# A change to a kernel

A Trainium2 kernel in raw Bass. Each change is traced through the code before it is run; then its result is given, and at the end why.

## The inputs

From the reference program:

~~~python
D_MODEL = 1024
BATCH = 1
SEQ = 256
DEPTH = 1
N_META = 16
SSD_EXPAND = 2
D_INNER = SSD_EXPAND * D_MODEL
SSD_HEADDIM = 64
SSD_HEADS = D_INNER // SSD_HEADDIM
SSD_GROUPS = 4
SSD_HPG = SSD_HEADS // SSD_GROUPS
D_STATE = 128
CONV_K = 4
CONV_DIM = D_INNER + 2 * SSD_GROUPS * D_STATE
CHUNK = 256
DT_MIN = 1e-3
DT_MAX = 1e-1
MLA_HEADS = 16
QK_NOPE = 64
QK_ROPE = 32
V_HEAD = 64
Q_LORA = 384
KV_LORA = 256
ROPE_THETA = 10000.0
Q_BLOCK = 128
N_EXPERTS = 32
TOP_K = 4
D_EXPERT = D_MODEL
SWIGLU_ALPHA = 1.702
SWIGLU_LIMIT = 7.0
MOE_BLOCK = 256
EPS = 1e-5
MLA_EPS = 1e-6
IN_SPLITS = [
    D_INNER,
    D_INNER + CONV_DIM,
    D_INNER + CONV_DIM + SSD_HEADS,
    D_INNER + CONV_DIM + SSD_HEADS + Q_LORA,
    D_INNER + CONV_DIM + SSD_HEADS + Q_LORA + KV_LORA + QK_ROPE,
]
IN_COLS = IN_SPLITS[-1] + 2 * D_MODEL
kernel_name = "meta_ssd_mla_gated_moe_block"
~~~

The reference program's inputs, by name, type and shape:

~~~text
x: float32 [1, 256, 1024]
meta_tokens: float32 [16, 1024]
norm_mix: float32 [1, 1024]
w_in: float32 [1, 1024, 7872]
conv_w: float32 [1, 4, 3072]
conv_b: float32 [1, 3072]
dt_bias: float32 [1, 32]
a_log: float32 [1, 32]
d_skip: float32 [1, 32]
ssd_norm: float32 [1, 2048]
w_ssd_out: float32 [1, 2048, 1024]
q_norm: float32 [1, 384]
w_uq: float32 [1, 384, 1536]
kv_norm: float32 [1, 256]
w_ukv: float32 [1, 256, 2048]
w_o: float32 [1, 1024, 1024]
w_out: float32 [1, 1024, 1024]
norm_ffn: float32 [1, 1024]
w_router: float32 [1, 1024, 32]
b_router: float32 [1, 32]
w_mlp1: float32 [1, 32, 1024, 2048]
b_mlp1: float32 [1, 32, 2048]
w_mlp2: float32 [1, 32, 1024, 1024]
b_mlp2: float32 [1, 32, 1024]
norm_final: float32 [1024]
~~~

## The kernel

This version passes the check below. Parts that the changes do not touch are left out, as marked.

~~~python
import concourse.bass as bass
from concourse import mybir
from contextlib import ExitStack
F32 = mybir.dt.float32
F32R = mybir.dt.float32r
I32 = mybir.dt.int32
U32 = mybir.dt.uint32
ALU = mybir.AluOpType
ACT = mybir.ActivationFunctionType
AX = mybir.AxisListType
P = 128
D = 1024
KD = D // P
NMETA, SEQ = 16, 256
# ... lines 15 to 25 left out
QH = NOPE + ROPE
QL, KVL = 384, 256
KQ, KKV = QL // P, KVL // P
E = 32
TOPK = 4
DE = 1024
SLOTS = 64
EPS, MLA_EPS = 1e-5, 1e-6
ALPHA, LIMIT = 1.702, 7.0
NEG = -1.0e30
# ... lines 36 to 67 left out
def meta_ssd_mla_moe(nc, x, meta, slabs, vecs, rows, w1, b1, w2, b2, out):
    ctx = ExitStack()
    with ctx:
# ... lines 71 to 92 left out
        iota_slot = sb("iota_slot", SLOTS)
# ... lines 94 to 98 left out
        bank = [ctx.enter_context(nc.psum_tensor(f"bank{i}", [P, 512], F32)) for i in range(8)]
        def w(at, n):
            return work[:, at:at + n]
        def sm(at, n):
            return small[:, at:at + n]
        def v(name, i=0, n=None):
            a, b = VEC[name]
            return vec[:, a + i:(b if n is None else a + i + n)]
# ... lines 107 to 163 left out
        nfin = [w(19968, 512), w(25032, 512)]
# ... lines 165 to 172 left out
        ob = w(6144, 512)
        scat = w(6656, SEQ)
        scat_last = w(13312, SEQ)
        actT_last = xgT
        hotw = w(6912, 256).rearrange("p (b i s) -> p b i s", b=2, i=2)
        hot = w(24832, 128).rearrange("p (b s) -> p b s", b=2)
        bsel = w(24960, SLOTS)
        pw = w(25024, 2)
# ... lines 181 to 186 stand in the diff
        dtv, dta, dt = sm(16, 96), sm(112, 96), sm(208, 96)
        dA, As = sm(304, 96), sm(400, 96)
        AT = sm(496, 256)
        negA = sm(752, 32)
        rmax, nmax = sm(784, 2), sm(786, 4).rearrange("p (i b) -> p i b", i=2)
        rsum = sm(790, 4).rearrange("p (i b) -> p i b", i=2)
        rinv = sm(794, 2)
        kr = w(R + 6912, 192).rearrange("p (i b r) -> p i b r", i=4, b=NB)
        wTs = sm(208, 256)
        lg = sm(16, 64).rearrange("p (b e) -> p b e", b=2)
        mx8 = sm(80, 16).rearrange("p (b e) -> p b e", b=2)
        idxf = sm(96, 16).rearrange("p (b e) -> p b e", b=2)
        e4 = sm(112, 8).rearrange("p (b e) -> p b e", b=2)
        nm4, s4, r4 = sm(120, 2), sm(122, 2), sm(124, 2)
        mask = sm(496, 64).rearrange("p (b e) -> p b e", b=2)
        rsn = sm(564, 2)
        ssh4 = sm(560, 4).rearrange("p (b n) -> p b n", b=2)
        PW = sm(624, 132).rearrange("p (i e) -> p i e", i=4)
# ... lines 205 to 210 stand in the diff
        slab_in = [sem(f"slab_in{i}") for i in range(3)]
        hn_hi_ready, hn_lo_ready, hi_ready, lo_ready = sem("hn_hi_ready"), sem("hn_lo_ready"), sem("hi_ready"), sem("lo_ready")
        so_half, attn_hi_ready, y2_hi_ready, y2_lo_ready = sem("so_half"), sem("attn_hi_ready"), sem("y2_hi_ready"), sem("y2_lo_ready")
        xres_in, rows_in, bias_in = sem("xres_in"), sem("rows_in"), sem("bias_in")
# ... lines 215 to 240 left out
        wout_done, h1_ready, h1_squared, xn_ready = sem("wout_done"), sem("h1_ready"), sem("h1_squared"), sem("xn_ready")
        h1_kept, wr_ready = sem("h1_kept"), sem("wr_ready")
        xn_trans, xnT_ready, xn_scaled = sem("xn_trans"), sem("xnT_ready"), sem("xn_scaled")
        rsn_ready, mask_ready, w_trans = sem("rsn_ready"), sem("mask_ready"), sem("w_trans")
# ... lines 245 to 257 stand in the diff
        UNITS += [("cv", c) for c in range(8)] + [("q", i) for i in range(8)] + [("v", i) for i in range(6)]
        UNITS += [("cv", 8 + c) for c in range(NX)] + [("z", c) for c in range(NX)] + [("g", c) for c in range(16)]
        U = {key: u for u, key in enumerate(UNITS)}
        def slab(name):
# ... lines 262 to 292 left out
        def _(sp):
            sp.dma_start(xtok[NMETA:P, 0, :], x[0:P - NMETA, :]).then_inc(x_in[0], 16)
            sp.dma_start(xtok[0:NMETA, 0, :], meta).then_inc(x_in[0], 16)
            sp.dma_start(vec[:, :], vecs).then_inc(vec_in, 16)
            sp.dma_start(xtok[:, 1, :], x[P - NMETA:2 * P - NMETA, :]).then_inc(x_in[1], 16)
            sp.dma_start(xtok[0:TAIL, 2, :], x[2 * P - NMETA:SEQ, :]).then_inc(x_in[2], 16)
            def first_expert(s, free):
                sp.wait_ge(*free)
                for k, (ks, _) in enumerate(W1_AT):
                    if ks == s:
                        sp.dma_start(w1_sb[k], w1[k * P:(k + 1) * P, :]).then_inc(w1_in[k], 16)
                for j, (js, _) in enumerate(W2_AT):
                    if js == s:
                        sp.dma_start(w2_sb[j], w2[2 * j * P:2 * (j + 1) * P, :].rearrange("(j p) n -> p j n", j=2)).then_inc(w2_in[j], 16)
            def load_w1(e, k, odd):
                buf, arrival = (w1_odd, w1_odd_in) if odd else (w1_sb, w1_in)
                sp.dma_start(buf[k], w1[bass.ds(e * D + k * P, P), :]).then_inc(arrival[k], 16)
            for i, (name, n) in enumerate(SLABS):
                s = SLOT_OF[name]
                turn = NEIGHBOURS[s].index(name)
                if turn:
                    sp.wait_ge(*used[NEIGHBOURS[s][turn - 1]])
                sp.dma_start(slab(name), slabs[:, OFF[i]:OFF[i] + n]).then_inc(slab_in[s], 16)
# ... lines 316 to 318 left out
                elif name == "so3":
                    sp.wait_ge(yn_ready, NX)
                    load_w1(1, 1, True)
            TURN = 11
            def load_up(e, t, odd):
                for k in range(KD):
                    if k < KD - 1:
                        sp.wait_ge(up_used, (t - 2) * (KD - 1) + k + 1)
                    else:
                        sp.wait_ge(up_done, t - 1)
                    load_w1(e, k, odd)
            def load_down(e, t):
                for j in range(len(W2_AT)):
                    if j < len(W2_AT) - 1:
                        sp.wait_ge(down_used, (t - 1) * (len(W2_AT) - 1) + j + 1)
                    else:
                        sp.wait_ge(down_done, t)
                    sp.dma_start(w2_sb[j], w2[bass.ds(e * DE + 2 * j * P, 2 * P), :].rearrange("(j p) n -> p j n", j=2)).then_inc(w2_in[j], 16)
# ... lines 337 to 344 left out
            sp.wait_ge(xn_ready, 4)
            load_w1(1, 6, True)
            sp.wait_ge(h1_squared, 4)
            sp.wait_ge(h1_kept, 1)
            load_w1(1, 7, True)
            load_up(2, 2, 0)
            with sp.Fori(0, TURN) as i:
# ... lines 352 to 360 left out
            sp.wait_ge(count_ready, 1)
            cm = sp.value_load(cmax_i[0:1, 0:1], min_val=0, max_val=SEQ)
            with sp.If(cm > SLOTS):
                with sp.Fori(1, SEQ // SLOTS) as r:
# ... lines 365 to 367 left out
                    with sp.Fori(0, E // 2 - 1) as i:
                        for odd in (0, 1):
                            e = 2 * i + odd
                            load_up(e + 2, r * E + e + 2, odd)
# ... lines 372 to 379 stand in the diff
            steps = 0
            def link(ins):
                nonlocal steps
                steps += 1
                ins.then_inc(pool_step, 1)
                pool.wait_ge(pool_step, steps)
# ... lines 386 to 388 left out
            pool.memset(sm(0, 16), 0.0)
# ... lines 390 to 393 left out
            pool.tensor_tensor(ident2[:, :], ident[:, 0:E + 1], ident[:, E:2 * E + 1], ALU.add)
# ... lines 395 to 401 left out
            link(pool.iota(iota_slot[:, :], pattern=[[1, SLOTS]], base=0, channel_multiplier=0,
# ... lines 403 to 405 left out
            for c in range(NX):
                pool.wait_ge(proj_read, U["z", c] + 1)
                link(pool.tensor_scalar(ztanh[:, c % 2, :], ztanh[:, c % 2, :], 1.0, None, ALU.add))
# ... lines 409 to 421 left out
            for n in range(2):
                pool.dma_start(b2all[SLOTS + n * E:SLOTS + (n + 1) * E, :], b2[:, n * 512:(n + 1) * 512]).then_inc(bias_in, 16)
# ... lines 424 to 427 left out
            pool.dma_start(nf, rows[:, 0:D]).then_inc(rows_in, 16)
            for n in range(2):
                pool.dma_start(nfin[n], rows[:, D + n * 512:D + (n + 1) * 512]).then_inc(rows_in, 16)
# ... lines 431 to 433 left out
            for b in range(2):
                for n in range(2):
                    half = slice(n * 512, (n + 1) * 512)
                    pool.wait_ge(h1_ready, 2 * b + n + 1)
                    pool.tensor_tensor(xn[:, b, half], h1[:, b, half], nf[:, half], ALU.mult).then_inc(xn_ready, 1)
# ... lines 439 to 444 stand in the diff
            for b in ORDER:
                n = BLOCKS[b][1]
                a.wait_ge(x_in[b], 16 if b else 32)
                a.activation(junk[0:n, b, :], xtok[0:n, b, :], ACT.Square, accum_out=ssx[0:n, b:b + 1]).then_inc(x_squared, 1)
# ... lines 449 to 452 left out
            def hn_hi_of(i):
                a.wait_ge(hnN_ready, i + 1)
                a.activation(hn_hi[:, 4 * i:4 * i + 4, :], hnN[:, 4 * i:4 * i + 4, :], ACT.Copy).then_inc(hn_hi_ready, 1)
            def hi_of(p):
# ... lines 457 to 459 left out
                a.activation(split[p % NSPLIT][:, 0], piece(p), ACT.Copy).then_inc(hi_ready, 1)
            for i, b in enumerate(ORDER):
# ... lines 462 to 464 left out
                a.activation(junk2[0:n, b * KVL:(b + 1) * KVL], ps[0:n, HEADS_S:HEADS_S + KVL], ACT.Square,
                             scale=rsx[0:n, b:b + 1], accum_out=ssk[0:n, b:b + 1])
                a.activation(mid[0:n, b, :], ps[0:n, 0:DKV], ACT.Copy, scale=rsx[0:n, b:b + 1]).then_inc(proj_read, 1)
# ... lines 468 to 473 left out
            for b in range(2):
                ps = unit("qa", b + 1)
                a.activation(junk2[:, 768 + b * QL:768 + (b + 1) * QL], ps[:, 0:QL], ACT.Square,
                             scale=rsxq[:, b:b + 1], accum_out=ssq[:, b:b + 1])
                a.activation(qa[:, b, :], ps[:, 0:QL], ACT.Copy, scale=rsxq[:, b:b + 1]).then_inc(proj_read, 1)
            def conv_in(c):
# ... lines 480 to 484 left out
                a.activation(xraw[:, c % 2, 3:3 + L], ps[:, 0:L], ACT.Copy)
# ... lines 486 to 489 left out
                a.activation(conv[:, c % 3, :], ps[:, 0:L], ACT.Identity, scale=v("conv_w", 4 * c + 3, 1),
                             bias=v("conv_b", c, 1)).then_inc(proj_read, 1)
# ... lines 492 to 503 left out
            a.activation(dt[:, :], dta[:, :], ACT.Exp, scale=-1.0).then_inc(act_step, 1)
            a.activation(negA[:, :], v("a_log"), ACT.Exp).then_inc(act_step, 1)
            a.wait_ge(act_step, 2)
            a.activation(dta[:, :], dt[:, :], ACT.Ln, bias=1.0).then_inc(dt_ln, 1)
            a.wait_ge(latent_trans, 1)
            a.activation(kTh[NOPE:P, 0, :], bank[7][NOPE:P, 0:L], ACT.Copy).then_inc(kpeT_ready, 1)
            a.activation(kTh[0:NOPE, 1, :], bank[7][0:NOPE, 0:L], ACT.Copy).then_inc(kpeT_ready, 1)
# ... lines 511 to 517 left out
            for i in range(8):
                ps = unit("q", i)
                b, part = i % 2, i // 2
                a.activation(q_sb[:, b, part * QL:(part + 1) * QL], ps[:, 0:QL], ACT.Copy,
                             scale=float(QH) ** -0.5).then_inc(proj_read, 1)
            a.wait_ge(cum_read, 1)
            a.activation(AT_hi[:, :], AT[:, :], ACT.Copy).then_inc(AT_hi_ready, 1)
            a.wait_ge(dA_ready, 1)
            for i in range(6):
                ps = unit("v", i)
                n = BLOCKS[i // 2][1]
                a.activation(V[0:n, i // 2, (i % 2) * 512:(i % 2 + 1) * 512], ps[0:n, :], ACT.Copy).then_inc(proj_read, 1)
                if i in (2, 4):
                    hi_of(8 + i // 2 - 1)
            def k_pair(i):
                a.wait_ge(k_done, i + 1)
                a.activation(kTh[0:NOPE, 0, :], bank[6][0:NOPE, 0:L], ACT.Copy).then_inc(kT_ready, 1)
                a.activation(kTh[NOPE:P, 1, :], bank[6][NOPE:P, 0:L], ACT.Copy).then_inc(kT_ready, 1)
            def exp_head(h):
                a.wait_ge(scores_read, h + 1)
                a.activation(probs[:, h % 2, 0, 0:L - P], probs[:, h % 2, 0, 0:L - P], ACT.Exp,
                             bias=nmax[:, h % 2, 0:1], accum_out=rsum[:, h % 2, 0:1])
                a.activation(probs[:, h % 2, 1, :], probs[:, h % 2, 1, :], ACT.Exp,
                             bias=nmax[:, h % 2, 1:2], accum_out=rsum[:, h % 2, 1:2]).then_inc(exp_done, 1)
            k_pair(0)
            exp_head(0)
            for h in range(MH):
# ... lines 545 to 550 left out
                if h and h % 2 == 0:
                    a.wait_ge(pv_done, h // 2)
                    a.activation(attn_hi[:, h // 2 - 1, :], bank[3][:, 0:SEQ], ACT.Copy).then_inc(attn_hi_ready, 1)
# ... lines 554 to 556 left out
                a.activation(pT[:, h % 2, 0:3 * P], bank[4][:, 0:3 * P], ACT.Copy).then_inc(pTa_ready, 1)
            tanh_of(8 + MH - 1)
            a.wait_ge(pv_done, KD)
            a.activation(attn_hi[:, KD - 1, :], bank[3][:, 0:SEQ], ACT.Copy).then_inc(attn_hi_ready, 1)
            def diff2_of(c):
# ... lines 562 to 564 left out
                for b, (lo, at) in enumerate(DECAY_AT):
                    col = b * HEADS_S + 2 * c + 1
                    last = a.activation(decay[:, c % 2, 1, at:at + SEQ - lo], bank[4][:, lo:SEQ], ACT.Relu,
                                        scale=-1.0, bias=As[:, col:col + 1])
                last.then_inc(diff2_ready, 1)
            def exp_decay(c):
# ... lines 571 to 573 left out
                a.activation(decay[:, c % 2, 1, :], decay[:, c % 2, 1, :], ACT.Exp, scale=-1.0).then_inc(decay_exp, 1)
            def squares_of(c):
# ... lines 576 to 578 left out
                a.activation(ysq[:, c % 4, :], y2T[:, c, :], ACT.Square, scale=0.5).then_inc(ysq_ready, 1)
# ... lines 580 to 582 left out
            def z_of(c):
# ... lines 584 to 586 left out
                a.activation(ztanh[:, c % 2, :], ps[:, 0:SEQ], ACT.Tanh, scale=0.5)
                a.activation(zcopy[:, c % 2, :], ps[:, 0:SEQ], ACT.Copy).then_inc(proj_read, 1)
# ... lines 589 to 599 left out
            for u in range(PSO - PG):
# ... lines 601 to 603 left out
                if stage == 3:
                    a.wait_ge(yn_ready, CHUNKS_PER_GROUP * (g + 1))
                    for c in range(CHUNKS_PER_GROUP * g, CHUNKS_PER_GROUP * (g + 1)):
                        a.activation(y2_hi[c], y2T[:, c, :], ACT.Copy).then_inc(y2_hi_ready, 1)
                if u < 16:
                    ps = unit("g", u)
                    a.activation(gt[:, u, :], ps[:, 0:SEQ], ACT.Tanh, scale=0.5).then_inc(proj_read, 1)
            for p in range(PSO + 2, len(PIECES)):
                hi_of(p)
            def square_half(b, n):
# ... lines 614 to 616 left out
                a.activation(hsq[:, n, :], h1[:, b, n * 512:(n + 1) * 512], ACT.Square,
                             accum_out=ssh4[:, b, n:n + 1]).then_inc(h1_squared, 1)
            def xn_copy(b, n):
                a.wait_ge(xn_trans, 2 * b + n + 1)
                a.activation(xnT[:, b, 4 * n:4 * n + 4, :].rearrange("p k t -> p (k t)"), bank[2 * b + n][:, :],
                             ACT.Copy).then_inc(xnT_ready, 1)
            def top_weights(b):
                a.wait_ge(top_ready, b + 1)
                a.activation(e4[:, b, :], mx8[:, b, 0:TOPK], ACT.Exp, bias=nm4[:, b:b + 1],
                             accum_out=s4[:, b:b + 1]).then_inc(top_exp, 1)
# ... lines 627 to 636 left out
            def gathered(n):
                a.wait_ge(gather_done, n)
                a.activation(xg[:, :], bank[7][:, :], ACT.Copy).then_inc(xg_ready, 1)
            def gatheredT(n):
                a.wait_ge(xg_trans, n)
                a.activation(xgT[:, :, :].rearrange("p j t -> p (j t)"), bank[7][:, :], ACT.Copy).then_inc(xgT_ready, 1)
            def expert_round(r):
                t0 = r * E
                def sig_of(t):
                    a.wait_ge(glu_ready, t + 1)
                    a.activation(act[:, :], glu[:, :], ACT.Tanh, scale=0.5 * ALPHA).then_inc(sig_ready, 1)
                def actT_of(t, actT=actT):
                    a.wait_ge(act_trans, t + 1)
                    a.activation(actT[:, :, :].rearrange("p j t -> p (j t)"), bank[7][:, :], ACT.Copy,
                                 scale=0.5).then_inc(actT_ready, 1)
                def ob_of(t, at=6):
                    a.wait_ge(down_done, t + 1)
                    a.activation(ob[:, :], bank[at][:, :], ACT.Copy).then_inc(ob_ready, 1)
                def step(t, gathers, routing):
                    actT_of(t)
                    if routing:
                        a.wait_ge(w_trans, 1)
                        a.activation(wTs[:, :], bank[7][:, 0:SEQ], ACT.Copy).then_inc(wT_ready, 1)
                    if gathers:
                        gathered(t + 3)
                        gatheredT(t + 3)
                    sig_of(t + 1)
                    if not gathers:
                        actT_of(t + 1, actT_last)
                    ob_of(t)
# ... lines 667 to 670 left out
                sig_of(t0)
                step(t0, True, r is FIRST)
                with a.Fori(1, E - 2) as e:
                    step(t0 + e, True, False)
# ... lines 675 to 681 stand in the diff
            expert_round(FIRST)
# ... lines 683 to 702 stand in the diff
            def link(ins):
                nonlocal steps
                steps += 1
                ins.then_inc(dve_step, 1)
                d.wait_ge(dve_step, steps)
            def rsqrt_guess(y, val):
                yi = y.bitcast(I32)
                link(d.tensor_scalar(yi, val.bitcast(I32), 1, None, ALU.logical_shift_right))
                link(d.tensor_scalar(yi, yi, -1.0, 1597463007.0, ALU.mult, ALU.add))
            def newton(y, val, tmp):
                link(d.tensor_tensor(tmp, y, y, ALU.mult))
                link(d.scalar_tensor_tensor(tmp, val, -0.5, tmp, ALU.mult, ALU.mult))
                link(d.scalar_tensor_tensor(y, tmp, 1.5, y, ALU.add, ALU.mult))
            def rsqrt(y, val, tmp, done=None):
                rsqrt_guess(y, val)
                for _ in range(2):
                    newton(y, val, tmp)
                link(d.tensor_tensor(tmp, y, y, ALU.mult))
                link(d.scalar_tensor_tensor(tmp, val, -0.5, tmp, ALU.mult, ALU.mult))
                last = d.scalar_tensor_tensor(y, tmp, 1.5, y, ALU.add, ALU.mult)
                if done is None:
# ... lines 724 to 726 left out
            def rsqrt_col(y, half, done):
                tmp = nrt[0:y.shape[0], 0:1]
                yi = y.bitcast(I32)
                link(d.tensor_scalar(yi, half.bitcast(I32), 1, None, ALU.logical_shift_right))
                link(d.tensor_scalar(yi, yi, -1.0, -554214945.0, ALU.mult, ALU.add))
                for i in range(3):
                    link(d.scalar_tensor_tensor(tmp, y, half, y, ALU.mult, ALU.mult))
                    last = d.scalar_tensor_tensor(y, tmp, -1.5, y, ALU.add, ALU.mult)
# ... lines 735 to 737 left out
            def rstd_col(y, src, n, eps, done):
                link(d.tensor_scalar(src, src, 0.5 / n, 0.5 * eps, ALU.mult, ALU.add))
                rsqrt_col(y, src, done)
            def rstd(dst, src, n, eps, done=None):
                cols = src.shape[1]
                link(d.tensor_scalar(src, src, 1.0 / n, eps, ALU.mult, ALU.add))
                rsqrt(dst, src, nrt[:, 0:cols], done)
            d.wait_ge(vec_in, 16)
            for i in range(6):
# ... lines 747 to 751 left out
                if i % 2:
                    d.wait_ge(x_squared, i // 2 + 1)
                    rstd_col(rsx[0:n, b:b + 1], ssx[0:n, b:b + 1], D, EPS, rsx_ready)
# ... lines 755 to 772 left out
            rstd(rsk, ssk, KVL, MLA_EPS)
# ... lines 774 to 784 left out
            for at in (KVL + ROPE, KVL + 2 * ROPE):
                d.tensor_tensor(ckk[:, :, at:at + 16], kr[:, 0], kr[:, 1], ALU.subtract)
                d.tensor_tensor(ckk[:, :, at + 16:at + ROPE], kr[:, 2], kr[:, 3], ALU.add)
            dt3 = dtv.rearrange("p (b h) -> p b h", b=NB)
            link(d.tensor_tensor(dt3, mid[:, :, 0:HEADS_S], v("dt_bias").unsqueeze(1).to_broadcast([P, NB, HEADS_S]), ALU.add))
# ... lines 790 to 793 left out
            rstd(rsq, ssq, QL, MLA_EPS)
# ... lines 795 to 797 left out
            def conv_of(c):
                d.wait_ge(proj_read, U["cv", c] + 1)
                dst, src = conv[:, c % 3, :], xraw[:, c % 2, :]
                for j in (0, 1):
                    link(d.scalar_tensor_tensor(dst, src[:, j:j + L], v("conv_w", 4 * c + j, 1), dst, ALU.mult, ALU.add))
                d.scalar_tensor_tensor(dst, src[:, 2:2 + L], v("conv_w", 4 * c + 2, 1), dst, ALU.mult,
                                       ALU.add).then_inc(conv_done, 1)
# ... lines 805 to 877 left out
            def max_head(h):
# ... lines 879 to 881 left out
                d.tensor_tensor_reduce(out=probs[:, h % 2, 0, 0:L - P], in0=bank[2][:, 0:L - P], in1=keymask[:, P:L],
                                       scale=1.0, scalar=NEG, op0=ALU.add, op1=ALU.max, accum_out=rmax[:, 0:1])
                link(d.tensor_tensor_reduce(out=probs[:, h % 2, 1, :], in0=bank[2][:, L - P:2 * L - P], in1=keymask[:, :],
                                            scale=1.0, scalar=NEG, op0=ALU.add, op1=ALU.max, accum_out=rmax[:, 1:2]))
# ... lines 886 to 935 left out
            def var_group(g):
                d.wait_ge(gsum_done, CHUNKS_PER_GROUP // 2 * (g + 1))
                d.tensor_scalar(var_g[:, g * SEQ:(g + 1) * SEQ], bank[7][:, 0:SEQ], 1.0 / 512, EPS, ALU.mult,
                                ALU.add).then_inc(gsum_read, 1)
            def ysum_of(c):
                d.wait_ge(ysq_ready, c + 1)
                d.tensor_tensor(ysq[:, c % 4 - 1, :], ysq[:, c % 4 - 1, :], ysq[:, c % 4, :], ALU.add).then_inc(ysum_ready, 1)
# ... lines 943 to 946 left out
            for c in range(NX):
# ... lines 948 to 957 left out
                d.scalar_tensor_tensor(yv, xT[:, c, NMETA:L], v("d_skip", c, 1), bank[3 + 2 * (c % 2)][:, 0:SEQ], ALU.mult,
                                       ALU.add).then_inc(ssdy_read, 1)
# ... lines 960 to 973 left out
            for u in range(PSO - PG):
# ... lines 975 to 979 left out
                if stage is not None:
                    val, rs, tmp = (t[:, g * SEQ:(g + 1) * SEQ] for t in (var_g, rstd_g, tmp_g))
# ... lines 982 to 994 left out
            for m in range(KD):
# ... lines 996 to 1000 left out
                d.tensor_tensor(mT[:, m, :], mT[:, m, :], mtmp[:, m % 2, :], ALU.add).then_inc(merged, 1)
            d.wait_ge(xres_in, 32)
            def residual_half(b, n):
                d.wait_ge(wout_done, 2 * b + n + 1)
                half = slice(n * 512, (n + 1) * 512)
                d.scalar_tensor_tensor(h1[:, b, half], bank[4 + 2 * n + b][:, :], 0.5, xres[:, b, half], ALU.mult,
                                       ALU.add).then_inc(h1_ready, 1)
# ... lines 1008 to 1014 left out
            def top4(b):
# ... lines 1016 to 1023 left out
                d.tensor_reduce(mask[:, b, :], chosen[:, b, :, :].rearrange("p j e -> p e j"), AX.X, ALU.add).then_inc(mask_ready, 1)
                d.tensor_scalar(nm4[:, b:b + 1], mx8[:, b, 0:1], -1.0, None, ALU.mult).then_inc(top_ready, 1)
            def weights(b):
# ... lines 1027 to 1031 left out
                link(d.tensor_reduce(PW[:, 2 + b, 0:E], chosen[:, b, :, :].rearrange("p j e -> p e j"), AX.X, ALU.add))
# ... lines 1033 to 1047 left out
            link(d.tensor_scalar(PW[:, 0:2, 0:E], PW[:, 0:2, 0:E], -1.0, None, ALU.add))
            def routing():
# ... lines 1050 to 1054 left out
                d.tensor_copy(wpad[:, :, SLOTS:P].rearrange("p b (n e) -> p b n e", n=2),
# ... lines 1056 to 1058 left out
            def expert_round(r, first):
                t0 = r * E
                def link_at(n):
                    def link(ins):
                        nonlocal n
                        n = n + 1
                        ins.then_inc(moe_step, 1)
                        d.wait_ge(moe_step, n)
# ... lines 1067 to 1070 left out
                def pick(e, link, gathers):
                    again(hot_ready, t0 + e)
                    link(d.tensor_copy(pw[:, :], PW[:, 0:2, bass.ds(e, 1)].rearrange("p i o -> p (i o)")))
                    if gathers is not None:
# ... lines 1075 to 1077 left out
                def select(e):
                    d.tensor_copy(bsel[:, :], ident2[:, bass.ds(e, 1)].to_broadcast([P, SLOTS])).then_inc(bsel_ready, 1)
                def swiglu(t, e, link, more):
# ... lines 1081 to 1094 left out
                    link(d.scalar_tensor_tensor(lin[:, :], lin[:, :], 1.0, glu[:, :], ALU.add, ALU.mult))
                    d.wait_ge(sig_ready, t + 1)
                    d.scalar_tensor_tensor(act[:, :], act[:, :], 1.0, lin[:, :], ALU.add, ALU.mult).then_inc(act_ready, 1)
                def weighted_hot(t, e, link):
# ... lines 1099 to 1101 left out
                    for b in range(2):
                        last = d.tensor_scalar(hotw[:, b, :, :], iota_slot[:, :].unsqueeze(1).to_broadcast([P, 2, SLOTS]),
                                               pww[:, b:b + 1], pww[:, 2 + b:3 + b], ALU.is_equal, ALU.mult)
                    last.then_inc(hotw_ready, 1)
                def scat_of(t, last):
                    d.wait_ge(scat_trans, t + 1)
                    if last:
                        d.tensor_copy(scat_last[:, :], bank[5][:, 0:SEQ]).then_inc(scat_ready, 1)
                    else:
                        d.tensor_copy(scat[:, :], bank[6][:, 0:SEQ]).then_inc(scat_ready, 1)
                def step(t, e, n, more, picks):
                    link = link_at(n)
                    swiglu(t, e, link, more)
                    weighted_hot(t, e, link)
                    if picks:
                        pick(e + 2, link, t + 2)
                    scat_of(t, not more)
# ... lines 1119 to 1126 left out
                    select(0)
                    pick(1, link_at(n0 + 1), t0 + 1)
                step(t0, 0, n0 + 2, True, True)
                with d.Fori(1, E - 2) as e:
# ... lines 1131 to 1136 stand in the diff
                with d.Fori(1, SEQ // SLOTS) as r:
# ... lines 1138 to 1156 stand in the diff
                return pe.matmul(o, lhsT, rhs, start=start, stop=stop)
            def take(name):
                pe.wait_ge(*arrived(name))
                return slab(name)
            def split_mm(o, p, hi, lo, start, stop):
                pe.wait_ge(lo_ready, p + 1)
                ws = split[p % NSPLIT]
                for k in range(KD):
                    mm(o, ws[:, 0, k, :], hi(k), start and k == 0, False)
                    mm(o, ws[:, 0, k, :], lo(k), False, False)
                    last = mm(o, ws[:, 1, k, :], hi(k), False, stop and k == KD - 1)
# ... lines 1168 to 1182 left out
            for i, b in enumerate(ORDER):
# ... lines 1184 to 1188 left out
                for k in range(KD):
                    last = mm(ps[0:n, 0:DKV], hnT[:, k, t0:t0 + n], wsl[:, k, :], k == 0, k == KD - 1)
                last.then_inc(proj_done, 1)
                if i == 1:
                    pe.wait_ge(rsx_ready, 3)
                    for c, (s0, m) in enumerate(BLOCKS):
                        mm(bank[6][:, s0:s0 + m], rsx[0:m, c:c + 1].to_broadcast([m, P]), ident[0:m, 0:m])
                    mm(bank[7][:, 0:2], shifted[:, P:2 * P], rsx[:, 0:2], True, False)
                    mm(bank[7][:, 0:2], shifted[0:NMETA, 0:P], rsx[0:NMETA, 1:3], False, True).then_inc(rsx_spread, 1)
            wsl = take("qa").rearrange("p (k n) -> p k n", k=KD)
            for b in (1, 2):
                ps = unit("qa", b)
                for k in range(KD):
                    last = mm(ps[:, 0:QL], hnT[:, k, NMETA + (b - 1) * P:NMETA + b * P], wsl[:, k, :], k == 0, k == KD - 1)
# ... lines 1203 to 1225 left out
            for i in range(4):
                o = bank[2][i * HEADS_S:(i + 1) * HEADS_S, :]
                mm(o[:, 0:SEQ], dAb[0], tri[:, NMETA:L], True, False)
                mm(o[:, P - NMETA:SEQ], dAb[1], tri[:, 0:P + NMETA], False, False)
                mm(o[:, SEQ - TAIL:SEQ], dAb[2][0:TAIL, :], tri[0:TAIL, 0:TAIL], False, True)
            for b, (_, n) in enumerate(BLOCKS):
                o = bank[3][0:n, b * HEADS_S:(b + 1) * HEADS_S]
                for i in range(b):
                    mm(o, ones[:, 0:n], dAb[i], i == 0, False)
                last = mm(o, tri[0:n, 0:n], dAb[b][0:n, :], b == 0, True)
            last.then_inc(cum_done, 1)
            def chunk_products():
                pe.wait_ge(conv_fin, 8)
                pe.wait_ge(kpeT_ready, 2)
                for g in range(GROUPS):
                    ps = bank[4 + g]
                    for (t0, n), (lo, at) in zip(BLOCKS, DECAY_AT):
                        last = mm(ps[0:n, at:at + SEQ - lo], BT[:, g, t0:t0 + n], CT[:, g, lo:SEQ])
                    last.then_inc(cb_done, 1)
            for half in range(2):
                wsl = take(f"uq{half}").rearrange("p (k n) -> p k n", k=KQ)
                for i in range(4 * half, 4 * half + 4):
                    b, part = i % 2, (i // 2) % 2
                    ps = unit("q", i)
                    for k in range(KQ):
                        last = mm(ps[:, 0:QL], qaT[:, k, b * P:(b + 1) * P], wsl[:, k, part * QL:(part + 1) * QL],
# ... lines 1252 to 1276 left out
            def scores_head(h):
# ... lines 1278 to 1282 left out
                mm(bank[2][:, L - P:2 * L - P], qTh[:, h % 2, P:SEQ], kTh[:, h % 2, :]).then_inc(scores_done, 1)
# ... lines 1284 to 1324 left out
            def acum_of(c):
# ... lines 1326 to 1328 left out
                for j in range(2):
                    half = slice(j * 2 * E, (j + 1) * 2 * E)
# ... lines 1331 to 1339 left out
            def gsum_of(i):
# ... lines 1341 to 1343 left out
                mm(bank[7][:, 0:SEQ], ones[:, :], ysq[:, i % 2 * 2, :], i % 2 == 0, i % 2 == 1).then_inc(gsum_done, 1)
# ... lines 1345 to 1351 left out
            for c in range(NX):
# ... lines 1353 to 1366 left out
                for b, ((_, n), (lo, at)) in enumerate(zip(BLOCKS, DECAY_AT)):
                    for j in range(2):
                        last = mm(bank[3 + 2 * (c % 2)][j * VH:(j + 1) * VH, lo:SEQ], xdt[0:n, c % 2, b, j * VH:(j + 1) * VH],
# ... lines 1370 to 1394 left out
            def wout_unit(b, n, ks):
                for k in ks:
# ... lines 1397 to 1400 left out
                    last = mm(bank[4 + 2 * n + b][:, :], mT[:, k, b * P:(b + 1) * P], wout[n][:, k, :], k == 0, k == KD - 1)
# ... lines 1402 to 1408 left out
            def logits(b, n):
# ... lines 1410 to 1412 left out
                for k in range(4 * n, 4 * n + 4):
                    last = mm(bank[4 + b][:, 0:E], xnT[:, b, k, :], v("w_router", k * E, E), k == 0, k == KD - 1)
# ... lines 1415 to 1428 left out
            def keep_h1(b, n):
                return mm(bank[2 * b + n][:, :], ident[:, :], h1[:, b, n * 512:(n + 1) * 512], True, False)
# ... lines 1431 to 1435 left out
            mm(bank[6][:, 0:E], tri[:, 0:P], mask[:, 0, :])
            mm(bank[6][:, E:2 * E], ones[:, :], mask[:, 0, :], True, False)
            pe.wait_ge(mask_ready, 2)
            mm(bank[6][:, E:2 * E], tri[:, 0:P], mask[:, 1, :], False, True).then_inc(pos_done, 1)
            mm(bank[5][:, 0:E], ones[:, :], mask[:, 0, :], True, False)
            mm(bank[5][:, 0:E], ones[:, :], mask[:, 1, :], False, True).then_inc(pos_done, 1)
# ... lines 1442 to 1448 left out
            def down_bias():
                pe.wait_ge(wT_ready, 1)
                pe.wait_ge(bias_in, 64)
                for b in range(2):
                    for n in range(2):
                        rows = slice(SLOTS + n * E, SLOTS + (n + 1) * E)
                        mm(bank[2 * b + n][:, :], wTs[rows, b * P:(b + 1) * P], b2all[rows, :], False, False)
            def gather(t):
                pe.wait_ge(hot_ready, t + 1)
                for b in range(2):
                    for j in range(2):
                        last = mm(bank[7][j * SLOTS:(j + 1) * SLOTS, :], hot[:, b, :], xn[:, b, j * 512:(j + 1) * 512], b == 0, b == 1)
# ... lines 1461 to 1464 left out
                    last = pe.transpose(bank[7][:, j * P:(j + 1) * P], xg[:, j * P:(j + 1) * P], ident[:, :])
                last.then_inc(xg_trans, 1)
            def act_transposes(t):
                pe.wait_ge(act_ready, t + 1)
# ... lines 1469 to 1483 stand in the diff
                    last = pe.transpose(bank[to][:, b * P:(b + 1) * P], hotw[:, b, :, :].rearrange("p i s -> p (i s)"), ident[:, :])
                last.then_inc(scat_trans, 1)
            def up_bias(t):
                pe.wait_ge(bsel_ready, t + 1)
                for j in range(2):
                    for i in range(2):
                        mm(bank[4 + i][j * SLOTS:(j + 1) * SLOTS, :], bsel[i * E:(i + 1) * E, :],
                           b1all[i * E:(i + 1) * E, j * 512:(j + 1) * 512], True, False)
            def up(t, pair, odd, between):
                pe.wait_ge(xgT_ready, t + 1)
                weights, arrival = (w1_odd, w1_odd_in) if odd else (w1_sb, w1_in)
                for k in range(KD):
                    between(k)
                    pe.wait_ge(arrival[k], 16 * (pair + 1))
                    for i in range(2):
                        for j in range(2):
                            last = mm(bank[4 + i][j * SLOTS:(j + 1) * SLOTS, :],
                                      xgT[:, k % 4, (k // 4) * SLOTS:(k // 4 + 1) * SLOTS],
# ... lines 1502 to 1504 left out
                last.then_inc(up_done, 1)
            def down(t, to=6, actT=actT, between=None):
                pe.wait_ge(actT_ready, t + 1)
# ... lines 1508 to 1514 stand in the diff
                    for j in range(2):
                        last = mm(bank[to][j * SLOTS:(j + 1) * SLOTS, :], actT[:, k % 4, (k // 4) * SLOTS:(k // 4 + 1) * SLOTS],
                                  w2_sb[k // 2][:, k % 2, j * 512:(j + 1) * 512], k == 0, k == KD - 1)
                    if k % 2 and k < KD - 1:
                        last.then_inc(down_used, 1)
                last.then_inc(down_done, 1)
            def expert_round(r):
                t0, pair0 = r * E, r * (E // 2)
                def step(t, pair, odd, gathers, scatters, routing):
                    def between(k):
                        if k == 2:
# ... lines 1526 to 1532 stand in the diff
                        elif k == 6 and gathers:
                            pe.wait_ge(actT_ready, t + 1)
                            if routing:
                                pe.wait_ge(wT_ready, 1)
                            gather(t + 2)
                    pe.wait_ge(up_read, t + 1)
                    up_bias(t + 1)
                    up(t + 1, pair, odd, between)
                    if gathers:
                        gather_trans(t + 2)
                    if routing:
                        down_bias()
                    if gathers:
                        down(t)
                    else:
                        pe.wait_ge(scat_ready, t + 1)
                        down(t, between=lambda: last_transposes(t + 1))
# ... lines 1550 to 1557 left out
                if r is not FIRST:
                    pe.wait_ge(ob_ready, t0)
                    pe.wait_ge(up_read, t0)
                    pe.wait_ge(scat_ready, t0)
                else:
                    pe.wait_ge(bias_in, 64)
                    pe.wait_ge(count_ready, 1)
                up_bias(t0)
# ... lines 1566 to 1572 stand in the diff
                step(t0 + E - 3, pair0 + E // 2 - 1, 0, True, True, False)
                step(t0 + E - 2, pair0 + E // 2 - 1, 1, False, True, False)
                if r is FIRST:
# ... lines 1576 to 1581 stand in the diff
            expert_round(FIRST)
# ... lines 1583 to 1591 stand in the diff
    def rows(a):
        return a.reshape(-1, P, a.shape[1]).transpose(1, 0, 2).reshape(P, -1)
    parts = {"dkv": np.concatenate([w_in[:, DT0:DT0 + HEADS_S], w_in[:, KV0:KV0 + KVL + ROPE]], axis=1),
             "qa": w_in[:, QA0:QA0 + QL], "B": w_in[:, B0:B0 + 512], "C": w_in[:, C0:C0 + 512],
# ... lines 1596 to 1607 left out
    return np.concatenate([rows(parts[name]) for name, _ in SLABS], axis=1)
# ... lines 1609 to 1630 left out
def kernel(**inputs):
# ... lines 1632 to 1635 left out
    arrays = {
        "x": inp["x"][0], "meta": inp["meta_tokens"], "slabs": pack_slabs(inp), "vecs": pack_vectors(inp),
        "rows": np.broadcast_to(np.concatenate([inp["norm_ffn"][0], inp["norm_final"]])[None, :], (P, 2 * D)),
        "w1": inp["w_mlp1"].reshape(E * D, 2 * DE), "b1": inp["b_mlp1"][0],
        "w2": inp["w_mlp2"].reshape(E * DE, D), "b2": inp["b_mlp2"][0],
# ... lines 1641 to 1644 left out
    out = nc.dram_tensor("out_dram", (SEQ, D), F32, kind="ExternalOutput").ap()
    meta_ssd_mla_moe(nc, *args, out)
    r = run_bass_kernel_spmd(nc, [arrays], core_ids=[0])
    return r.results[0]["out_dram"].reshape(1, SEQ, D)
~~~

## The check

Each version is built for the chip and then run in the instruction-level simulator with its race detector on. The run must end, and the outputs must be finite and agree with the reference within bounds. A version can fail by a data race, a semaphore race, a deadlock, NaN or inf, wrong values, a read of memory that it has not written, or a refusal by the build. The simulator fills memory that was never written with NaN and refuses most reads of bytes that still belong to an earlier tile.

## Change 1, to the kernel above

~~~diff
--- before.py
+++ after.py
@@ -181,6 +181,7 @@
         pww = w(25028, 4)
         wpad = w(6144, 256).rearrange("p (b t) -> p b t", b=2)
         fin = w(3072, 2048).rearrange("p (b d) -> p b d", b=2)
+        h2_copy = w(5632, 512)
         hsq_end = w(7168, 2048).rearrange("p (b d) -> p b d", b=2)
         ssx, ssk, ssq = sm(0, 3), sm(3, 3), sm(6, 2)
         rsx, rsk, rsq = sm(8, 3), sm(11, 3), sm(14, 2)
@@ -205,6 +206,7 @@
         ssh, rsh, cmax = sm(796, 2), sm(798, 2), sm(800, 1)
         nrt = sm(801, 3)
         rsxq = sm(804, 2)
+        root2, ms2, eps_col, spare = sm(128, 2), sm(130, 2), sm(132, 1), sm(133, 1)
         def sem(name):
             return ctx.enter_context(nc.semaphore(name))
         vec_in, x_in = sem("vec_in"), [sem(f"x_in{b}") for b in range(NB)]
@@ -245,13 +247,14 @@
         logits_done, top_ready, top_exp, route_ready = sem("logits_done"), sem("top_ready"), sem("top_exp"), sem("route_ready")
         pos_done, wT_ready, count_ready = sem("pos_done"), sem("wT_ready"), sem("count_ready")
         moe_zero, moe_step = sem("moe_zero"), sem("moe_step")
+        ob_low_ready, h2_copied, sqrt_loaded, eps_ready = sem("ob_low_ready"), sem("h2_copied"), sem("sqrt_loaded"), sem("eps_ready")
         hot_ready, hotw_ready, bsel_ready = sem("hot_ready"), sem("hotw_ready"), sem("bsel_ready")
         gather_done, xg_ready, xg_trans, xgT_ready = sem("gather_done"), sem("xg_ready"), sem("xg_trans"), sem("xgT_ready")
         up_done, glu_ready, up_read, sig_ready = sem("up_done"), sem("glu_ready"), sem("up_read"), sem("sig_ready")
         act_ready, scat_trans, scat_ready, act_trans, actT_ready = (sem("act_ready"), sem("scat_trans"), sem("scat_ready"),
                                                                    sem("act_trans"), sem("actT_ready"))
         down_done, ob_ready, scattered = sem("down_done"), sem("ob_ready"), sem("scattered")
-        h2_squared, h2_scaled, rsh_ready, y0_ready, y1_ready, y_out = (sem("h2_squared"), sem("h2_scaled"), sem("rsh_ready"), sem("y0_ready"), sem("y1_ready"),
+        h2_squared, h2_scaled, ssh_ready, ms_ready, rsh_ready, y0_ready, y1_ready, y_out = (sem("h2_squared"), sem("h2_scaled"), sem("ssh_ready"), sem("ms_ready"), sem("rsh_ready"), sem("y0_ready"), sem("y1_ready"),
                                                            sem("y_out"))
         ORDER = (0, 1, 2)
         UNITS = [("dkv", b) for b in ORDER] + [("qa", b) for b in (1, 2)]
@@ -372,8 +375,8 @@
                             load_down(e + 1, r * E + e + 1)
                     load_down(E - 1, r * E + E - 1)
             for n in range(2):
-                sp.wait_ge(y0_ready, n + 1)
-                sp.dma_start(out[0:P, n * 512:(n + 1) * 512], fin[:, 0, n * 512:(n + 1) * 512]).then_inc(y_out, 16)
+                sp.wait_ge(y1_ready, n + 1)
+                sp.dma_start(out[P:2 * P, n * 512:(n + 1) * 512], fin[:, 1, n * 512:(n + 1) * 512]).then_inc(y_out, 16)
             sp.wait_ge(y_out, 64)
         @block.gpsimd
         def _(pool):
@@ -439,6 +442,8 @@
                 pool.wait_ge(xn_ready, 2 * b + 2)
                 pool.wait_ge(rsn_ready, b + 1)
                 pool.tensor_scalar(xn[:, b, :], xn[:, b, :], rsh[:, b:b + 1], None, ALU.mult).then_inc(xn_scaled, 1)
+            pool.wait_ge(h2_copied, 1)
+            pool.tensor_tensor(fin[:, 0, 512:D], h2_copy, nfin[1][:, :], ALU.mult).then_inc(h2_scaled, 1)
         @block.scalar
         def _(a):
             a.wait_ge(meta_zero, 1)
@@ -675,7 +680,9 @@
                 step(t0 + E - 2, False, False)
                 if r is FIRST:
                     cm.append(a.value_load(cmax_i[0:1, 0:1], min_val=0, max_val=SEQ))
-                ob_of(t0 + E - 1, 4)
+                a.activation(spare, root2[:, 0:1], ACT.Sqrt).then_inc(sqrt_loaded, 1)
+                a.wait_ge(down_done, t0 + E)
+                a.activation(ob[:, 0:256], bank[4][:, 0:256], ACT.Copy).then_inc(ob_ready, 1)
             FIRST = 0
             cm = []
             a.wait_ge(count_ready, 1)
@@ -683,20 +690,22 @@
             with a.If(cm[0] > SLOTS):
                 with a.Fori(1, SEQ // SLOTS) as r:
                     expert_round(r)
-            for b in range(2):
-                a.wait_ge(scattered, b + 1)
-                for n in range(2):
-                    if b:
-                        a.wait_ge(h2_scaled, n + 1)
-                    a.activation(hsq_end[:, b, n * 512:(n + 1) * 512], bank[2 * b + n][:, :], ACT.Square,
-                                 accum_out=ssh4[:, b, n:n + 1]).then_inc(h2_squared, 1)
+                a.wait_ge(scattered, 4 * (SEQ // SLOTS))
+            for b, n in ((0, 0), (1, 0), (1, 1)):
+                a.wait_ge(scattered, 2 * b + n + 1)
+                a.activation(hsq_end[:, b, n * 512:(n + 1) * 512], bank[2 * b + n][:, :], ACT.Square,
+                             accum_out=ssh4[:, b, n:n + 1]).then_inc(h2_squared, 1)
+            a.wait_ge(eps_ready, 1)
+            a.wait_ge(ssh_ready, 1)
+            a.activation(root2, ssh[:, :], ACT.Sqrt, scale=1.0 / D, bias=eps_col).then_inc(ms_ready, 1)
             a.wait_ge(rsh_ready, 1)
+            a.wait_ge(h2_scaled, 2)
             for n in range(2):
                 half = slice(n * 512, (n + 1) * 512)
-                a.activation(fin[:, 1, half], fin[:, 1, half], ACT.Copy, scale=rsh[:, 1:2]).then_inc(y1_ready, 1)
+                a.activation(fin[:, 0, half], fin[:, 0, half], ACT.Copy, scale=rsh[:, 0:1]).then_inc(y0_ready, 1)
             for n in range(2):
-                a.wait_ge(y1_ready, n + 1)
-                a.dma_start(out[P:2 * P, n * 512:(n + 1) * 512], fin[:, 1, n * 512:(n + 1) * 512]).then_inc(y_out, 16)
+                a.wait_ge(y0_ready, n + 1)
+                a.dma_start(out[0:P, n * 512:(n + 1) * 512], fin[:, 0, n * 512:(n + 1) * 512]).then_inc(y_out, 16)
         @block.vector
         def _(d):
             steps = 0
@@ -1131,6 +1140,9 @@
                     step(t0 + e, e, e * LINKS + (n0 + 2), True, True)
                 step(t0 + E - 2, E - 2, n0 + 2 + (E - 2) * LINKS, True, False)
                 step(t0 + E - 1, E - 1, n0 + 2 + (E - 2) * LINKS + 2, False, False)
+                d.wait_ge(down_done, t0 + E)
+                d.tensor_copy(ob[:, 256:512], bank[4][:, 256:512]).then_inc(ob_low_ready, 1)
+            d.memset(eps_col, EPS).then_inc(eps_ready, 1)
             expert_round(0, True)
             cm = d.value_load(cmax_i[0:1, 0:1], min_val=0, max_val=SEQ)
             with d.If(cm > SLOTS):
@@ -1138,19 +1150,28 @@
                     d.tensor_scalar(PW[:, 0:2, 0:E], PW[:, 0:2, 0:E], -float(SLOTS), None, ALU.add).then_inc(moe_step, 1)
                     d.wait_ge(moe_step, r * PER_ROUND)
                     expert_round(r, False)
+                d.wait_ge(scattered, 4 * (SEQ // SLOTS))
             d.wait_ge(rows_in, 48)
             d.wait_ge(scattered, 2)
-            for b, n in ((1, 0), (1, 1), (0, 0)):
-                if b == 0:
-                    d.wait_ge(h2_squared, 1)
-                d.tensor_tensor(fin[:, b, n * 512:(n + 1) * 512], bank[2 * b + n][:, :], nfin[n][:, :], ALU.mult).then_inc(h2_scaled, 1)
-            d.wait_ge(h2_scaled, 3)
+            d.tensor_copy(h2_copy, bank[1][:, :]).then_inc(h2_copied, 1)
+            d.wait_ge(h2_copied, 1)
+            d.tensor_tensor_reduce(out=hsq_end[:, 0, 512:D], in0=h2_copy, in1=bank[1][:, :], scale=1.0, scalar=0.0,
+                                   op0=ALU.mult, op1=ALU.add, accum_out=ssh4[:, 0, 1:2]).then_inc(h2_squared, 1)
+            d.wait_ge(h2_squared, 2)
+            d.tensor_tensor(fin[:, 0, 0:512], bank[0][:, :], nfin[0][:, :], ALU.mult).then_inc(h2_scaled, 1)
             d.wait_ge(h2_squared, 4)
-            link(d.tensor_tensor(ssh[:, :], ssh4[:, :, 0], ssh4[:, :, 1], ALU.add))
-            rstd(rsh, ssh, D, EPS, rsh_ready)
+            d.tensor_tensor(ssh[:, :], ssh4[:, :, 0], ssh4[:, :, 1], ALU.add).then_inc(ssh_ready, 1)
+            d.wait_ge(ssh_ready, 1)
+            link(d.tensor_scalar(ms2, ssh[:, :], 1.0 / D, EPS, ALU.mult, ALU.add))
+            d.wait_ge(ms_ready, 1)
+            y, tmp = rsh[:, :], nrt[:, 0:2]
+            link(d.reciprocal(y, root2))
+            link(d.tensor_tensor(tmp, y, y, ALU.mult))
+            link(d.scalar_tensor_tensor(tmp, ms2, -0.5, tmp, ALU.mult, ALU.mult))
+            d.scalar_tensor_tensor(y, tmp, 1.5, y, ALU.add, ALU.mult).then_inc(rsh_ready, 1)
             d.wait_ge(rsh_ready, 1)
-            d.tensor_scalar(fin[:, 0, 0:512], fin[:, 0, 0:512], rsh[:, 0:1], None, ALU.mult).then_inc(y0_ready, 1)
-            d.scalar_tensor_tensor(fin[:, 0, 512:D], bank[1][:, :], rsh[:, 0:1], nfin[1][:, :], ALU.mult, ALU.mult).then_inc(y0_ready, 1)
+            for n in range(2):
+                d.scalar_tensor_tensor(fin[:, 1, n * 512:(n + 1) * 512], bank[2 + n][:, :], rsh[:, 1:2], nfin[n][:, :], ALU.mult, ALU.mult).then_inc(y1_ready, 1)
         @block.tensor
         def _(pe):
             def mm(o, lhsT, rhs, start=True, stop=True):
@@ -1469,15 +1490,20 @@
                 for j in range(4):
                     last = pe.transpose(bank[7][:, j * P:(j + 1) * P], act[:, j * P:(j + 1) * P], ident[:, :])
                 last.then_inc(act_trans, 1)
-            def scatter(t, scat=scat, stop=False):
+            def scatter(t):
                 pe.wait_ge(ob_ready, t + 1)
                 pe.wait_ge(scat_ready, t + 1)
                 for b in range(2):
                     for n in range(2):
                         rows = slice(n * SLOTS, (n + 1) * SLOTS)
-                        last = mm(bank[2 * b + n][:, :], scat[rows, b * P:(b + 1) * P], ob[rows, :], False, stop)
-                    if stop:
-                        last.then_inc(scattered, 1)
+                        mm(bank[2 * b + n][:, :], scat[rows, b * P:(b + 1) * P], ob[rows, :], False, False)
+            def scatter_last(t, r):
+                pe.wait_ge(ob_ready, t + 1)
+                pe.wait_ge(ob_low_ready, r + 1)
+                for b in range(2):
+                    for n in range(2):
+                        rows = slice(n * SLOTS, (n + 1) * SLOTS)
+                        mm(bank[2 * b + n][:, :], scat_last[rows, b * P:(b + 1) * P], ob[rows, :], False, True).then_inc(scattered, 1)
             def hot_transposes(t, to=6):
                 pe.wait_ge(hotw_ready, t + 1)
                 for b in range(2):
@@ -1508,7 +1534,7 @@
                 if between is None:
                     pe.wait_ge(scat_ready, t + 1)
                 for k in range(KD):
-                    if between is not None and k == 4:
+                    if between is not None and k == (2 if to == 4 else 4):
                         between()
                     if k % 2 == 0:
                         pe.wait_ge(w2_in[k // 2], 16 * (t + 1))
@@ -1526,7 +1552,7 @@
                             act_transposes(t)
                         elif k == 4:
                             if scatters:
-                                scatter(t - 1, scat_last if t is t0 else scat)
+                                scatter(t - 1)
                             hot_transposes(t)
                             if routing:
                                 weights_trans()
@@ -1566,7 +1592,7 @@
                 gather_trans(t0)
                 up(t0, pair0, 0, first_between)
                 gather_trans(t0 + 1)
-                step(t0, pair0, 1, True, r is not FIRST, r is FIRST)
+                step(t0, pair0, 1, True, False, r is FIRST)
                 with pe.Fori(0, E // 2 - 2) as i:
                     step(t0 + 2 * i + 1, pair0 + i + 1, 0, True, True, False)
                     step(t0 + 2 * i + 2, pair0 + i + 1, 1, True, True, False)
@@ -1576,6 +1602,8 @@
                     cm.append(pe.value_load(cmax_i[0:1, 0:1], min_val=0, max_val=SEQ))
                 pe.wait_ge(up_read, t0 + E)
                 down(t0 + E - 1, 4, actT_last, lambda: scatter(t0 + E - 2))
+                pe.wait_ge(scat_ready, t0 + E)
+                scatter_last(t0 + E - 1, r)
             FIRST = 0
             pe.wait_ge(xn_scaled, 2)
             cm = []
@@ -1583,9 +1611,6 @@
             with pe.If(cm[0] > SLOTS):
                 with pe.Fori(1, SEQ // SLOTS) as r:
                     expert_round(r)
-                pe.wait_ge(ob_ready, E * (SEQ // SLOTS))
-                pe.wait_ge(scat_ready, E * (SEQ // SLOTS))
-            scatter(E - 1, scat_last, True)
 def pack_slabs(inp):
     import numpy as np
     w_in, w_ukv = inp["w_in"][0], inp["w_ukv"][0].reshape(KVL, MH, NOPE + VH)
~~~

### Trace

1. Hunks in diff order.
 - `h2_copy = w(5632, 512)` takes work columns 5632..6143.
 - `root2, ms2, eps_col, spare` take small columns 128..133.
 - New semaphores: `ob_low_ready, h2_copied, sqrt_loaded, eps_ready, ssh_ready, ms_ready`.
 - SP stores block 1 of `fin` on `y1_ready`, in place of block 0.
 - Pool writes `fin[:, 0, 512:D]` from `h2_copy` and `nfin[1]`.
 - ScalarE round end: a dummy Sqrt, then only `ob[:, 0:256]` from bank 4.
 - ScalarE tail: squares of banks 0, 2, 3, a Sqrt into `root2`, scaling of `fin` block 0, its store.
 - VectorE round end: `ob[:, 256:512]` from bank 4; a memset of `eps_col`; waits of 16 on `scattered` inside the `If`.
 - VectorE tail: copy and square of bank 1, product with bank 0, reciprocal plus one Newton step, block 1 from banks 2 and 3.
 - TensorE: `scatter` loses its options, `scatter_last` runs every round and increments `scattered` per bank, `between` moves to k == 2 when `to == 4`, and the first step of a round scatters nothing.

2. Space and first reads in `small`. Columns 128..133 lie inside `dta = sm(112, 96)`, columns 112..207. `a.activation(dta[:, :], dt[:, :], ACT.Ln, bias=1.0)` writes all of them, so the dummy Sqrt reads written bytes of block 0. That Ln value is ln(1 + exp(..)), which is not negative. Any later rewrite is in left-out lines. `r4 = sm(124, 2)` ends at 125, below 128. `eps_col` is written before `eps_ready`, and ScalarE waits on it before using it as bias. Nothing fails on the printed lines.

3. `h2_copy`. Its columns end at 6144, where `ob` starts; `fin` ends at 5120 and `hsq_end` starts at 7168. The first write follows `d.wait_ge(scattered, 2)`. By then the last down projection and its inputs are consumed, because matmuls complete in program order. The matmuls still to come read only `ob` and `scat_last = w(13312, SEQ)`. The earlier owner of 5632 is in left-out lines, so no fault can be drawn from it.

4. Scatter bookkeeping, round 0, t0 = 0. `step(0, ...)` used to scatter t = -1 only when `r is not FIRST`; now it never does. Steps 1 to 30 scatter experts 0 to 29. The last `down(31, 4, ...)` calls `scatter(30)` at k == 2, which waits for `ob_ready` 31. ScalarE's `ob_of(30)` depends on `down_done` 31, signalled before that down. No cycle. `scatter_last(31, 0)` waits for `ob_ready` 32, `ob_low_ready` 1 and `scat_ready` 32. Round 1 repeats with 64 and 2, and expert 31 is no longer deferred. Each expert is scattered once.
 `scattered` reaches 4 after round 0 and 16 after four rounds, matching `4 * (SEQ // SLOTS)`.

5. The split of the last `ob`. ScalarE: `a.wait_ge(down_done, t0 + E)` then `a.activation(ob[:, 0:256], bank[4][:, 0:256], ACT.Copy)`. VectorE: `d.wait_ge(down_done, t0 + E)` then `d.tensor_copy(ob[:, 256:512], bank[4][:, 256:512])`.
 The SBUF halves are disjoint. Is the bank also safe? Both operands are bank 4, partitions 0..127, so every quadrant is shared; only columns differ.
 Does anything order the two? In round 0 both wait for 32 on the same semaphore. ScalarE increments `ob_ready`, which VectorE does not wait for. VectorE increments `ob_low_ready`, which only TensorE waits for.
 Could VectorE be held until later? Its preceding `scat_of` needs the last `scat_trans`, raised by `last_transposes(t + 1)` during `down(30)`, before the last down begins. ScalarE's preceding work is `ob_of(30)` and a one-column Sqrt, also released before it. Both engines can be parked on `down_done` 32 when it rises, and both start reading bank 4.
 The Trainium skill's PSUM page states that two different engines on one bank and quadrant raise `PSUM_COLLISION`, ScalarE-read with VectorE-read and disjoint columns included, and that colliding readers mostly get wrong data. This one does not close.

6. Does the rest of the kernel treat two readers as a conflict? In the old tail, VectorE waited `h2_squared` 1 before reading bank 0, and ScalarE waited `h2_scaled` n + 1 before squaring banks 2 and 3. Those waits separate two readers of one bank. The new tail keeps that care: bank 0 goes to VectorE after a wait on ScalarE's square, and bank 1 is read by VectorE alone. Banks 2 and 3 go to VectorE after `h2_squared` 4. The bank 4 pair is the only printed new place without such a wait.

7. `h2_squared`. ScalarE adds three and VectorE adds one; VectorE waits for 2, then for 4. The 4 is the total. The 2 can be met by ScalarE's first plus VectorE's own, or by ScalarE's first two. Either set contains ScalarE's first, since VectorE supplies only one, so the bank 0 read is safe. Yet different increments can meet the wait, which is a semaphore-race candidate. It lies after the whole expert round, later than step 5. `h2_scaled` 2, with one from Pool and one from VectorE, is a total.

8. Tail arithmetic. `root2` = sqrt(ssh/D + eps), `ms2` = ssh/D + eps, y = 1/root2, then y(1.5 - 0.5·ms2·y²). Correct. `reciprocal` waits for `ms_ready`, and every later link is waited. Pool's product follows `h2_copied`, which VectorE raises after `rows_in` 48, so `nfin[1]` is present. Four stores of 16 give `y_out` 64. The block 0 store waits on both scalings. Values and termination hold.

9. Bank 4 reuse. Round 1 rewrites bank 4 with `up_bias(t0)`, after `scatter_last` waited for both halves of `ob`. TensorE is therefore ordered against both readers; only the two readers lack order.

10. Weighing. The unordered ScalarE and VectorE reads of bank 4 come first, in round 0, on any input, released by the same semaphore value. The mixed `h2_squared` wait of 2 comes later and is only possible. The forecast is a PSUM bank conflict between the two copies out of bank 4. The remaining doubt is whether the detector counts two reads.

Verdict before the run: it fails with a data race (chance of passing: 23 in 100).

### Result

The version failed with a data race.

~~~text
PsumBankConflict: PSUM bank conflict (core 0): Activation READ(bank4) and the earlier DVE READ(bank4) both use PSUM bank 4, partitions 0-31, and nothing orders them: the earlier instruction is DVE instruction #1175 and engine Activation is only synchronized with DVE instructions through #1173.
Prior Instruction I-3735 : DVE TensorCopy wait:S[down_done]>=32 out=[dt.float32@work_set+6400:[[25736, 128], [1, 256]]] in=[dt.float32@bank4_set+256:[[512, 128], [1, 256]]]  update:S[ob_low_ready]++1
Current Instruction I-2157 : ACT Activation wait:S[down_done]>=32 out=[dt.float32@work_set+6144:[[25736, 128], [1, 256]]] in=[dt.float32@bank4_set:[[512, 128], [1, 256]], 0, 1, 0] func=ActivationFunctionType.Copy  update:S[ob_ready]++1
~~~

## Trying a fix

Step 5 found this: DVE #1175 (columns 256 up) and the Activation copy share bank 4, both released by `down_done` 32; Activation knows DVE only through #1173. VectorE must also wait for `ob_ready`. Step 7's mixed `h2_squared` 2 becomes a wait for 1 before VectorE's increment.

~~~diff
--- before.py
+++ after.py
@@ -1142,4 +1142,5 @@
                 step(t0 + E - 1, E - 1, n0 + 2 + (E - 2) * LINKS + 2, False, False)
                 d.wait_ge(down_done, t0 + E)
+                d.wait_ge(ob_ready, t0 + E)
                 d.tensor_copy(ob[:, 256:512], bank[4][:, 256:512]).then_inc(ob_low_ready, 1)
             d.memset(eps_col, EPS).then_inc(eps_ready, 1)
@@ -1156,7 +1157,7 @@
             d.tensor_copy(h2_copy, bank[1][:, :]).then_inc(h2_copied, 1)
             d.wait_ge(h2_copied, 1)
+            d.wait_ge(h2_squared, 1)
             d.tensor_tensor_reduce(out=hsq_end[:, 0, 512:D], in0=h2_copy, in1=bank[1][:, :], scale=1.0, scalar=0.0,
                                    op0=ALU.mult, op1=ALU.add, accum_out=ssh4[:, 0, 1:2]).then_inc(h2_squared, 1)
-            d.wait_ge(h2_squared, 2)
             d.tensor_tensor(fin[:, 0, 0:512], bank[0][:, :], nfin[0][:, :], ALU.mult).then_inc(h2_scaled, 1)
             d.wait_ge(h2_squared, 4)
~~~

ScalarE raises `ob_ready` to `t0 + E` only after its bank 4 read, so VectorE reads afterwards. ScalarE waits for nothing that VectorE's copy signals, so no cycle arises. `h2_squared` 1 can now be met only by ScalarE's bank 0 square, and 4 stays the total. The remaining risk is an earlier owner of `h2_copy` or the spare columns in left-out lines; a pass is likely. Chance of passing: 81 in 100.

The patched version passed the check.

The pass shows that the check finds no fault in the kernel with `d.wait_ge(ob_ready, t0 + E)` and the moved `h2_squared` wait together; neither hunk ran alone, and the patched version was not run on a chip. The patch cures the fault and keeps the split of `ob`. It gives up the overlap of the two bank 4 copies, and that of VectorE's bank 1 square with ScalarE's bank 0 square.

## Why change 1 failed

The deciding rule is in the Trainium skill's PSUM page, and the checker enforces it: two engines may not use one bank and quadrant at once, two reads and disjoint columns included. Before the change, `ob_of(t0 + E - 1, 4)` made ScalarE the only engine copying the down result out of bank 4.

A chip would be harmed where the two reads overlap in time: that page measured `PSUM_COLLISION` for ScalarE-read with VectorE-read, with mostly wrong data for colliding readers. This kernel on a chip is not run.

The trace in hindsight. Step 5 decided it. The result settles the doubt left in step 10: the detector does count two reads.

Step 7's candidate was not reached by the failing run. If the wait for 2 counts ScalarE's first increment and VectorE's own, ScalarE's second is ordered after the first, but neither after VectorE's nor after the wait, so it races. In the patched version the wait is for 1 and stands before VectorE's square. VectorE's increment then follows the wait, and ScalarE's later two follow the one counted. Whether the checker would have refused the mixed wait is not run.

Steps 2 and 3 left later writers of the small columns and the earlier owner of `h2_copy` to left-out lines. The patched version keeps both allocations and passes.

To carry over. When two of TensorE, ScalarE and VectorE access one PSUM bank in the same 32-partition quadrant, check that waits order them, directly or through another engine, even if both only read and their columns are disjoint; a shared producer semaphore releases both and does not order them against each other.
